# A change to a kernel

A Trainium2 kernel in Tile. Each change is traced through the code before it is run; then its result is given, and at the end why.

## The inputs

From the reference program:

~~~python
D_MODEL = 1024
BATCH = 1
SEQ = 1024
DEPTH = 1
PLE_DIM = 256
SB_HEADS = 8
SB_HEAD_DIM = 64
SB_WIDTH = SB_HEADS * SB_HEAD_DIM
SB_BLOCK = 128
ML_HEADS = 4
ML_HEAD_DIM = 128
ML_WIDTH = ML_HEADS * ML_HEAD_DIM
ML_CHUNK = 128
CONV_WIDTH = 4
PEER_HEADS = 8
PEER_KEYS = 128
PEER_EXPERTS = PEER_KEYS * PEER_KEYS
PEER_QDIM = 256
PEER_HALF = PEER_QDIM // 2
PEER_TOPK = 16
PEER_BLOCK = 128
ALPHA = (2.0 * DEPTH) ** 0.25
BETA = (8.0 * DEPTH) ** -0.25
LN_EPS = 1e-5
IN_SIZES = (SB_WIDTH, SB_WIDTH, SB_WIDTH, ML_WIDTH, ML_WIDTH, ML_WIDTH, ML_WIDTH, ML_HEADS, ML_HEADS, D_MODEL, D_MODEL)
IN_WIDTH = sum(IN_SIZES)
kernel_name = 'hybrid_stickbreak_mlstm_peer_deepnorm'
_first_inputs = setup_inputs
~~~

The reference program's inputs, by name, type and shape:

~~~text
x: float32 [1, 1024, 1024]
p: float32 [1, 1, 1024, 256]
ln0_g: float32 [1024]
ln0_b: float32 [1024]
w_in: float32 [1, 1024, 5640]
b_igate: float32 [1, 4]
b_fgate: float32 [1, 4]
conv_w: float32 [1, 4, 1024]
conv_b: float32 [1, 1024]
w_branch_sb: float32 [1, 512, 1024]
w_branch_ml: float32 [1, 512, 1024]
w_out: float32 [1, 1024, 1024]
ln1_g: float32 [1, 1024]
ln1_b: float32 [1, 1024]
peer_wq: float32 [1, 1024, 2048]
peer_k1: float32 [1, 128, 128]
peer_k2: float32 [1, 128, 128]
peer_u: float32 [1, 16384, 1024]
peer_v: float32 [1, 16384, 1024]
w_ple_gate: float32 [1, 1024, 1024]
w_ple: float32 [1, 256, 1024]
ln2_g: float32 [1, 1024]
ln2_b: float32 [1, 1024]
~~~

## The kernel

This version passes the check below. Parts that the changes do not touch are left out, as marked.

~~~python
import math
from contextlib import ExitStack
from itertools import chain
import concourse.bass as bass
import concourse.tile as tile
from concourse import mybir
from concourse._compat import with_exitstack
from concourse.masks import make_identity
F32 = mybir.dt.float32
F32R = mybir.dt.float32r
U32 = mybir.dt.uint32
U16 = mybir.dt.uint16
AF = mybir.ActivationFunctionType
OP = mybir.AluOpType
AX = mybir.AxisListType
D = 1024
S = 1024
P = 128
NTB = S // P
NH = 8
NM = 4
NE = 16384
ALPHA = 2.0 ** 0.25
LN_EPS = 1e-5
NEG = -(2.0 ** 100)
LOW = -3.0e38
ROW_US = 1.7
CD = 20
ED = 1
RANKS = [(0, 0, 1, 16), (16, 1, 2, 8), (24, 2, 3, 5), (29, 3, 4, 4), (33, 4, 5, 3), (36, 5, 8, 2), (42, 8, 16, 1)]
NC50 = 50
BLOCKS = [(0, 1), (2, 3, 4), (5, 6, 7)]
DENSE = (7, 3, 4)
OFF = (0, 256, 0)
DOFF = 256
SLOTS = 5
W = 384
TABLES = {AF.Exp: "natural_log_exp_and_others", AF.Ln: "natural_log_exp_and_others",
          AF.Sigmoid: "sigmoid_and_others", AF.Gelu: "gelu_and_others"}
class Merge:
    def __init__(self, *gens):
        self.live = [[0.0, i, g] for i, g in enumerate(gens)]
    def __iter__(self):
        now = 0.0
        while self.live:
            e = min(self.live, key=lambda x: x[:2])
            try:
                e[0] += next(e[2])
            except StopIteration:
                self.live.remove(e)
                continue
            t = min(x[0] for x in self.live)
            yield max(0.0, t - now)
            now = max(now, t)
class Stream:
    def __init__(self, load, ahead):
        self.items, self.load, self.ahead = [], load, ahead
        self.n, self.out = 0, []
    def get(self, ap):
        assert self.items[self.n] is ap
        while len(self.out) < len(self.items) and len(self.out) <= self.n + self.ahead:
            self.out.append(self.load(self.items[len(self.out)]))
        self.n += 1
        return self.out[self.n - 1]
@with_exitstack
def body(ctx: ExitStack, tc: tile.TileContext, a, out):
    nc = tc.nc
    sb = ctx.enter_context(tc.tile_pool(name="sb", bufs=1))
    ps = ctx.enter_context(tc.tile_pool(name="ps", bufs=1, space=bass.MemoryType.PSUM))
    dr = ctx.enter_context(tc.tile_pool(name="dr", bufs=1, space=bass.MemoryType.DRAM))
    vec, pe, pool, dma = nc.vector, nc.tensor, nc.gpsimd, nc.sync
    def order(after, before, kind=mybir.DependencyClass.NoSync):
        tc.add_manual_dep(after.ins, before.ins.name,
                          mybir.DependencyInfo(kind, mybir.DependencyReason.DATA), reason="order")
    class Chain:
        def __init__(self, depth):
            self.depth, self.past = depth, []
        def __getattr__(self, op):
            def f(*args, **kw):
                x = getattr(vec, op)(*args, **kw)
                self.past.append(x)
                if len(self.past) > self.depth:
                    order(x, self.past.pop(0), mybir.DependencyClass.Sync)
                return x
            return f
    class Act:
        table = load = None
        used = []
        switches = 0
        def activation(self, o, i, f, **kw):
            want = TABLES.get(f)
            if want and want != self.table:
                self.load, self.table = nc.scalar.preload_act_table_set(want), want
                self.switches += 1
                for x in self.used:
                    order(self.load, x)
                self.used = []
            x = nc.scalar.activation(o, i, f, **kw)
            if want:
                order(x, self.load)
                self.used.append(x)
        def loose(self, o, i, f):
            x = nc.scalar.activation(o, i, f)
            if self.table not in (None, TABLES[f]):
                order(nc.scalar.preload_act_table_set(self.table), x)
        def copy(self, o, i):
            nc.scalar.activation(o, i, AF.Copy)
    act = Act()
    def T(shape, dt, tag, bufs=1):
        return sb.tile(shape, dt, name=tag, tag=tag, bufs=bufs)
    def PT(tag, shape=(P, 512)):
        return ps.tile(list(shape), F32, name=tag, tag=tag, bufs={"g": 4, "z": 2, "m": 2}[tag])
    def big(name, shape):
        return sb.tile(list(shape), F32, name=name, tag="big", bufs=1)
    def c6(name, shape=(P, 4, W)):
        return sb.tile(list(shape), F32, name=name, tag="c6", bufs=2)
    def c4(name, shape=(P, D)):
        return sb.tile(list(shape), F32, name=name, tag="c4", bufs=7)
    def c2(name, shape=(P, 512)):
        return sb.tile(list(shape), F32, name=name, tag="c2", bufs=12)
# ... lines 121 to 128 left out
    tmp = c2("tmp")
    pool.affine_select(tmp[:, :P], zero[:, :P], pattern=[[-1, P]], compare_op=OP.is_gt, fill=NEG, base=0,
                       channel_multiplier=1)
    maskz = T([P, P], F32R, "maskz")
    vec.tensor_copy(maskz, tmp[:, :P])
    tmp = c2("tmp")
    pool.affine_select(tmp[:, :P], zero[:, :P], pattern=[[1, P]], compare_op=OP.is_ge, fill=NEG, base=0,
                       channel_multiplier=-1)
    maskm = T([P, P], F32R, "maskm")
# ... lines 138 to 140 left out
    iota50 = T([P, NC50], F32, "iota50")
    pool.iota(iota50, pattern=[[1, NC50]], base=0, channel_multiplier=0, allow_small_or_imprecise_dtypes=True)
    iota128 = T([P, P], F32, "iota128")
    pool.iota(iota128, pattern=[[1, P]], base=0, channel_multiplier=0, allow_small_or_imprecise_dtypes=True)
    convw = T([P, 8, 4], F32, "convw")
    dma.dma_start(convw, a["convw"])
    convb = T([P, 8], F32, "convb")
    dma.dma_start(convb, a["convb"])
    bif = T([64, 1], F32, "bif")
    dma.dma_start(bif[0:NM], a["b_i"])
    dma.dma_start(bif[32:32 + NM], a["b_f"])
    k12 = T([P, 2, P], F32, "k12")
    dma.dma_start(k12, a["k12"])
    def load_piece(ap):
        wf = T([P] + list(ap.shape[1:]), F32, "wf", 8)
        dma.dma_start(wf, ap)
        return wf
    stream = Stream(load_piece, 4)
    def resident(t, w=W):
        return lambda pc: t[:, 2 * pc:2 * pc + 2, :w]
    def gemm(unit, other, blocks, evac, wide, width):
        npc = len(unit)
        acc = [PT("g") for _ in blocks]
        for pc in range(npc):
            w = stream.get(unit[pc])
            o = other(pc)
            for n, b in enumerate(blocks):
                c = slice(b * P, (b + 1) * P)
                for kk in range(2):
                    first, last = pc == 0 and kk == 0, pc == npc - 1 and kk == 1
                    if wide:
                        pe.matmul(acc[n], o[:, kk, c], w[:, kk, :], start=first, stop=last)
                    else:
                        pe.matmul(acc[n][:, :width], w[:, kk, c], o[:, kk, :], start=first, stop=last)
            us = len(blocks) * 8 * (width * 0.4167 + 3) * 1e-3
            if pc < npc - 1:
                yield us
        for n in range(len(acc)):
            evac(n, acc[n])
        yield us
    def load_ln(i):
        r = []
        for n in "gb":
            src = a[f"ln{i}_{n}"]
            t = c4(f"ln{n}_")
            dma.dma_start(t, bass.AP(tensor=src.tensor, offset=src.offset, ap=[[0, P], [1, D]]))
            r.append(t)
        return r
    def layer_norm(xs, g, b):
        n = len(xs)
        st = T([P, 3, 2, 6], F32, "st", 2)
        mv = T([P, 3, 2], F32, "mv", 2)
        for i, xt in enumerate(xs):
            for c in range(2):
                vec.bn_stats(st[:, i, c, :], xt[:, c * 512:(c + 1) * 512])
            vec.bn_aggr(mv[:, i, :], st[:, i])
        r = T([P, 3, 3], F32, "rs", 2)
        ve, r0, r1 = (r[:, i, :n] for i in range(3))
        vec.tensor_scalar(ve, mv[:, :n, 1], LN_EPS, None, op0=OP.add)
        vec.tensor_scalar(r0.bitcast(U32), ve.bitcast(U32), 1, 0x7fffff00, op0=OP.logical_shift_right,
                          op1=OP.bitwise_xor)
        vec.tensor_scalar(r0, r0, 2.0 ** -65.5675, None, op0=OP.mult)
        for _ in range(3):
            vec.tensor_tensor(r1, r0, r0, op=OP.mult)
            vec.tensor_tensor(r1, r1, ve, op=OP.mult)
            vec.tensor_scalar(r1, r1, -0.5, 1.5, op0=OP.mult, op1=OP.add)
            vec.tensor_tensor(r0, r0, r1, op=OP.mult)
        for i, xt in enumerate(xs):
            vec.scalar_tensor_tensor(xt, xt, mv[:, i, 0:1], g, op0=OP.subtract, op1=OP.mult)
        for i, xt in enumerate(xs):
            vec.scalar_tensor_tensor(xt, xt, r[:, 1, i:i + 1], b, op0=OP.mult, op1=OP.add)
            yield i
    def transpose_to(xt, xT, b):
        for q in range(2):
            pt = PT("m")
            for k in range(4):
                pe.transpose(pt[:, k * P:(k + 1) * P], xt[:, (4 * q + k) * P:(4 * q + k + 1) * P], ident)
            c = (slice(None), slice(4 * q, 4 * q + 4), slice(b * P, (b + 1) * P))
            act.copy(xT[c], pt.rearrange("p (k t) -> p k t", k=4))
    h1Ts = T([P, 8, SLOTS * P], F32, "h1T")
    halo = T([P, 8, 3], F32, "halo")
    vec.memset(halo, 0.0)
    Cst = []
    for h in range(NM):
        t = T([P, 129], F32, f"C{h}")
        vec.memset(t, 0.0)
        Cst.append(t)
    mprev = T([NM, 1], F32, "mprev")
    vec.memset(mprev, 0.0)
    h0d = dr.tile([S, D], F32, name="h0d")
    h1d = dr.tile([S, D], F32, name="h1d")
    kTd = dr.tile([4, P, S], F32, name="kTd")
    vSd = dr.tile([4, P, NTB, P], F32, name="vSd")
    gated = [dr.tile([16, P, len(b) * P], F32, name=f"gated{i}") for i, b in enumerate(BLOCKS)]
    ogd = dr.tile([NTB, P, 512], F32, name="ogd")
    based = dr.tile([S, D], F32, name="based")
    ND = len(DENSE)
    Gd = dr.tile([ND, 8, 2, P, 64, 16], F32, name="Gd")
    def units(name):
        ap = a[name]
        return [[ap[u, pc] for pc in range(ap.shape[1])] for u in range(ap.shape[0])]
    plan = []
    def planned(name, order=None):
        us = units(name)
        r = []
        for u in (range(len(us)) if order is None else order):
            stream.items += us[u]
            r.append(us[u])
        return r
    for i, blk in enumerate(BLOCKS):
        q = {"main": planned("wmain", (3, 4, 6, 1, 2, 0, 5)), "gate": planned("wgate"), "sb": planned("wbsb"),
             "ml": planned("wbml"), "out": planned("wout"), "q": planned("wq"), "ple": []}
        for u in range(2):
            q["ple"].append((planned("wpg", (u,))[0], planned("wple", (u,))[0]))
        plan.append(q)
    experts = [(a["uE"][e], a["v"][e * P:(e + 1) * P, :]) for e in range(P)]
    stream.items += [x for e in experts for x in e]
    class Blk:
        pass
    blks = []
    for i, tbs in enumerate(BLOCKS):
        o = Blk()
        o.i, o.tbs, o.n, o.w, o.t0, o.q = i, tbs, len(tbs), len(tbs) * P, tbs[0] * P, plan[i]
        o.h1T = h1Ts[:, :, OFF[i]:OFF[i] + o.w]
        blks.append(o)
    def pre(o):
        g, b = load_ln(0)
        o.big = big("hcy", (P, 3, 8, W))
        o.hT, o.cqk, o.yT = (o.big[:, i] for i in range(3))
        for j in range(o.n):
            xt = c4("xt")
            r = slice(o.t0 + j * P, o.t0 + (j + 1) * P)
            dma.dma_start(xt, a["x"][r, :])
            for _ in layer_norm([xt], g, b):
                yield 4.0
            dma.dma_start(h0d[r, :], xt)
            transpose_to(xt, o.hT, j)
            yield 3.0
    def project(o):
        w, t0, hT = o.w, o.t0, o.hT
        rh = resident(hT, w)
        wiff = c2("wiff", (P, 8, 64))
        vec.memset(wiff[:, :, :36], 0.0)
        for c in range(2):
            dma.dma_start(wiff[:, :, 32 * c:32 * c + 4], a["wif"][:, :, 4 * c:4 * c + 4])
        pg = PT("m")
        for k in range(8):
            pe.matmul(pg[:36, :w], wiff[:, k, :36], hT[:, k, :w], start=k == 0, stop=k == 7)
        o.g = T([36, W], F32, "ifg", 1)[:, :w]
        F = slice(32, 32 + NM)
        fl = c2("fl")[:, :w]
        vec.tensor_scalar(o.g[0:NM], pg[0:NM, :w], bif[0:NM], None, op0=OP.add)
        vec.tensor_scalar(o.g[F], pg[F, :w], bif[F], None, op0=OP.add)
        act.activation(fl[F], o.g[F], AF.Abs)
        act.activation(fl[F], fl[F], AF.Exp, scale=-1.0)
        act.activation(fl[F], fl[F], AF.Ln, bias=1.0)
        vec.scalar_tensor_tensor(o.g[F], o.g[F], 0.0, fl[F], op0=OP.min, op1=OP.subtract)
        yield 24 * w * 0.42e-3
        o.qT = c6("qT")
        o.vx = T([P, 3, NM, 129], F32, "vx", 1)
        vec.memset(o.vx[:, :, :, 128:129], 1.0)
        def ev_conv(m, p_):
            raw = c2("raw")
            vec.tensor_copy(raw[:, 0:3], halo[:, m, :])
            act.activation(raw[:, 3:3 + w], p_[:, :w], AF.Copy)
            vec.tensor_copy(halo[:, m, :], raw[:, w:w + 3])
            y = c2("cy")[:, :w]
            act.activation(y, raw[:, 3:3 + w], AF.Identity, bias=convb[:, m:m + 1], scale=convw[:, m, 0:1])
            for j in range(1, 4):
                vec.scalar_tensor_tensor(y, raw[:, 3 - j:3 - j + w], convw[:, m, j:j + 1], y,
                                         op0=OP.mult, op1=OP.add)
            sg = c2("csg")[:, :w]
            act.activation(sg, y, AF.Sigmoid)
            vec.scalar_tensor_tensor(o.cqk[:, m, :w], y, 1.0 if m < 4 else 128.0 ** -0.5, sg,
                                     op0=OP.mult, op1=OP.mult)
        wm = o.q["main"]
        yield from gemm(wm[0], rh, range(4), ev_conv, False, w)
        yield from gemm(wm[1], rh, range(4), lambda m, p_: ev_conv(m + 4, p_), False, w)
        def stored(dst, n, func=AF.Copy):
            def f(m, p_):
                t = c2("stored")[:, :n]
                act.activation(t, p_[:, :n], func)
                d = dst(m)
                dma.dma_start(d, t if len(d.shape) == 2 else t.rearrange("p (a b) -> p a b", a=4))
            return f
        tb = o.tbs
        yield from gemm(wm[2], rh, range(o.n), stored(lambda n: ogd[tb[n]], 512, AF.Sigmoid), True, 512)
        yield from gemm(wm[3], rh, range(4), stored(lambda m: kTd[m, :, t0:t0 + w], w), False, w)
        yield from gemm(wm[4], rh, range(o.n), stored(
            lambda n: vSd[:, :, tb[n], :].rearrange("a p d -> p a d"), 512), True, 512)
        yield from gemm(wm[5], rh, range(4), lambda m, p_: act.activation(o.qT[:, m, :w], p_[:, :w], AF.Copy),
                        False, w)
        o.stored = stored
    def values(o):
        yield from gemm(o.q["main"][6], resident(o.hT, o.w), range(o.n), lambda n, p_: act.activation(
            o.vx[:, n, :, 0:128], p_.rearrange("p (h d) -> p h d", h=NM), AF.Copy), True, 512)
    def gates(o):
        rh = resident(o.hT, o.w)
        for i in range(4):
            yield from gemm(o.q["gate"][i], rh, range(4),
                            o.stored(lambda m, i=i: gated[o.i][i * 4 + m], o.w), False, o.w)
    def attention(o):
        o.os = c6("osT")
        kl = o.t0 + o.w
        work = []
        for pr in range(4):
            for j in range(o.n):
                for e in range(2):
                    nb = o.tbs[j] + 1
                    cs = [(4, nb - 4), (0, 4)] if nb > 4 else [(0, nb)]
                    row = {"pr": pr, "j": j, "e": e, "nb": nb, "carry": 0.0, "done": [], "n": len(cs)}
                    work += [(row, lo, n, i == 0) for i, (lo, n) in enumerate(cs)]
        kv = {}
        def load(pr):
            kt = c4("kt")
            dma.dma_start(kt[:, :kl], kTd[pr, :, :kl])
            vt = c4("vt", (P, NTB, P))
            dma.dma_start(vt[:, :kl // P, :], vSd[pr, :, :kl // P, :])
            kv[pr] = kt, vt
        load(0)
        live = {}
        def s1(k):
            row, lo, n, first = work[k]
            pr, w = row["pr"], n * P
            if pr + 1 not in kv and pr < 3:
                load(pr + 1)
            rows = slice(row["e"] * 64, row["e"] * 64 + 64)
            tsl = slice(row["j"] * P, (row["j"] + 1) * P)
            pz = PT("z")
            pe.matmul(pz[:, :w], o.qT[rows, pr, tsl], kv[pr][0][rows, lo * P:lo * P + w], start=True, stop=True)
            if first:
                pe.matmul(pz[:, w - P:w], identr, maskz, start=False, stop=True, skip_group_check=True)
            sp = c2("asp")[:, :w]
            act.activation(sp, pz[:, :w], AF.Abs, scale=0.125)
# ... lines 375 to 379 left out
        def s2(k):
            row = work[k][0]
            pz, sp, rt = live[k]
            vec.tensor_tensor_scan(sp[:, ::-1], sp[:, ::-1], rt[:, ::-1], row["carry"], OP.add, OP.add)
            row["carry"] = sp[:, 0:1]
            vec.scalar_tensor_tensor(rt, pz, 0.125, sp, op0=OP.mult, op1=OP.subtract)
            act.activation(rt, rt, AF.Exp)
        def s3(k):
            row, lo, n, first = work[k]
            rt = live.pop(k)[2]
            pw = PT("m")
            for s in range(n):
                pe.transpose(pw[:, s * P:(s + 1) * P], rt[:, s * P:(s + 1) * P], ident)
            wT = c2("awT")
            act.copy(wT[:, :n * P], pw[:, :n * P])
            row["done"].append((lo, n, wT))
# ... lines 396 to 409 left out
        N = len(work)
# ... lines 411 to 420 left out
    def mlstm(o):
        li, lf, cqk, vx = o.g[0:NM], o.g[32:32 + NM], o.cqk, o.vx
        for j in range(o.n):
# ... lines 424 to 426 left out
            R = c2("mR", (P, 4, P))
            bcum, M, nM = (R[0:NM, i, :] for i in (1, 2, 3))
            R = R[0:68, 0, :]
            vec.memset(R, 0.0)
            G = R[0:NM, :]
# ... lines 432 to 463 left out
            E = c2("mE", (P, NM, P))
# ... lines 465 to 476 left out
            for hp in range(2):
# ... lines 478 to 492 left out
                for e in range(2):
                    h = 2 * hp + e
                    pe.matmul(pC[:, e, :], kn[:, h, :], vx[:, j, h, :], start=True, stop=True)
                for e in range(2):
                    h = 2 * hp + e
# ... lines 498 to 500 left out
            dn = T([P, NM], F32, "mdn", 2)
            act.activation(dn, nd[:, :, 128], AF.Abs)
            vec.tensor_tensor(dn, dn, ae[:, 1, :], op=OP.max)
            vec.reciprocal(dn, dn)
# ... lines 505 to 510 left out
            for h in range(NM):
                pe.transpose(po[:, h * P:(h + 1) * P], om[:, h, :], ident)
            act.activation(cqk[:, 0:4, tsl], po.rearrange("p (k t) -> p k t", k=4), AF.Copy)
            yield 2.0
    def branch(o):
        w = o.w
        yT = o.yT
        for br, src in enumerate((o.os, o.cqk)):
            for u in range(2):
                def ev(m, p_):
                    gt = c2("gtl")[:, :w]
                    dma.dma_start(gt, gated[o.i][8 * br + u * 4 + m])
                    act.activation(gt, gt, AF.Sigmoid)
                    yt = yT[:, u * 4 + m, :w]
                    if br == 0:
                        vec.tensor_tensor(yt, p_[:, :w], gt, op=OP.mult)
                    else:
                        vec.tensor_tensor(gt, p_[:, :w], gt, op=OP.mult)
                        vec.tensor_tensor(yt, yt, gt, op=OP.add)
                yield from gemm(o.q["sb" if br == 0 else "ml"][u], resident(src, w),
                                range(4), ev, False, w)
        mx = [c4("mx") for _ in range(o.n)]
        for j in range(o.n):
            dma.dma_start(mx[j], h0d[o.t0 + j * P:o.t0 + (j + 1) * P, :])
        g, b = load_ln(1)
        wo = [[stream.get(p) for p in o.q["out"][u]] for u in range(2)]
        for n in range(o.n):
            for u in range(2):
                acc = PT("g")
                for k in range(8):
                    pe.matmul(acc, yT[:, k, n * P:(n + 1) * P], wo[u][k // 2][:, k % 2, :],
                              start=k == 0, stop=k == 7)
                c = slice(u * 512, (u + 1) * 512)
                vec.scalar_tensor_tensor(mx[n][:, c], mx[n][:, c], ALPHA, acc, op0=OP.mult, op1=OP.add)
                yield 7.0
            for _ in layer_norm([mx[n]], g, b):
                dma.dma_start(h1d[o.t0 + n * P:o.t0 + (n + 1) * P, :], mx[n])
                transpose_to(mx[n], o.h1T, n)
                yield 1.0
    def keys(o):
        w = o.w
        r1 = resident(o.h1T, w)
        o.VI = [(T([P, 2, NH, 16], F32, "V", 3), T([P, 2, NH, 16], U16, "I", 3)) for _ in range(o.n)]
        def ev_q(u):
            def f(m, p_):
                hh = u * 4 + m
                head, half = hh // 2, hh % 2
                q = c2("pq")[:, :w]
                act.activation(q, p_[:, :w], AF.Copy)
                psc = PT("m")
                for j in range(o.n):
                    pe.matmul(psc[:, j * P:(j + 1) * P], q[:, j * P:(j + 1) * P], k12[:, half, :],
                              start=True, stop=True)
                sc = c2("sc", (P, 4, P))
                act.activation(sc[:, :o.n], psc[:, :w].rearrange("p (j n) -> p j n", j=o.n), AF.Copy)
                for j in range(o.n):
                    V, I = o.VI[j]
                    v, i = V[:, half, head, :], I[:, half, head, :]
                    vec.max(v[:, 0:8], sc[:, j, :])
                    vec.max_index(i[:, 0:8], v[:, 0:8], sc[:, j, :])
                    vec.match_replace(sc[:, j, :], v[:, 0:8], sc[:, j, :], LOW)
                    vec.max(v[:, 8:16], sc[:, j, :])
                    vec.max_index(i[:, 8:16], v[:, 8:16], sc[:, j, :])
            return f
        for u in range(4):
            yield from gemm(o.q["q"][u], r1, range(4), ev_q(u), False, w)
    def embed(o):
        r1 = resident(o.h1T, o.w)
        pTf = c4("pTf", (P, 2, 512))[:, :, :o.w]
        dma.dma_start(pTf, a["pT"][:, :, o.t0:o.t0 + o.w])
        for u in range(2):
            c = slice(u * 512, (u + 1) * 512)
            gs = [c2("gs") for _ in range(o.n)]
            yield from gemm(o.q["ple"][u][0], r1, range(o.n),
                            lambda n, p_: act.activation(gs[n], p_, AF.Sigmoid), True, 512)
            def ev_p(n, p_):
                r = slice(o.t0 + n * P, o.t0 + (n + 1) * P)
                h = c2("h1p")
                dma.dma_start(h, h1d[r, c])
                vec.tensor_tensor(gs[n], gs[n], p_, op=OP.mult)
                vec.scalar_tensor_tensor(h, h, ALPHA, gs[n], op0=OP.mult, op1=OP.add)
                dma.dma_start(based[r, c], h)
            yield from gemm(o.q["ple"][u][1], lambda pc: pTf, range(o.n), ev_p, True, 512)
    chosen = {}
    cvec, evec = Chain(CD), Chain(ED)
    def choose(o, tbs):
        for tb in tbs:
            j = tb - o.tbs[0]
            V, I = o.VI[j]
            t4 = c2("top", (P, 4, P))
            fI = t4[:, 0:2, :].rearrange("p a (h k) -> p a h k", h=NH)
            ts = t4[:, 2, :].rearrange("p (h k) -> p h k", h=NH)
# ... lines 603 to 607 left out
            for of, a0, a1, nb in RANKS:
                na = a1 - a0
                for dst, src in ((cv, V), (ci, fI)):
                    d = dst[:, :, of:of + na * nb]
                    if na == 1:
                        cvec.tensor_tensor(d, src[:, 0, :, a0:a1].to_broadcast([P, NH, nb]), src[:, 1, :, 0:nb],
                                          op=OP.add)
                    elif nb == 1:
                        cvec.tensor_tensor(d, src[:, 0, :, a0:a1], src[:, 1, :, 0:1].to_broadcast([P, NH, na]),
                                          op=OP.add)
                    else:
                        cvec.tensor_tensor(d.rearrange("p h (a b) -> p h a b", b=nb),
                                          src[:, 0, :, a0:a1, None].to_broadcast([P, NH, na, nb]),
                                          src[:, 1, :, None, 0:nb].to_broadcast([P, NH, na, nb]), op=OP.add)
            yield 2.0
            pos = T([P, NH, 16], U32, "pos", 1)
# ... lines 624 to 634 left out
            for h in range(NH):
                eq = c4("eq", (P, 16, NC50))
                cvec.tensor_tensor(eq, iota50[:, None, :].to_broadcast([P, 16, NC50]),
                                  fp[:, h, :, None].to_broadcast([P, 16, NC50]), op=OP.is_equal)
                cvec.tensor_tensor(eq, eq, ci[:, h, None, :].to_broadcast([P, 16, NC50]), op=OP.mult)
                cvec.tensor_reduce(idf[:, h, :], eq, axis=AX.X, op=OP.add)
                yield 2.6
            vidx = T([P, P], U32, "vidx", 5)
            cvec.tensor_copy(vidx, idf.rearrange("p h k -> p (h k)"))
            gt = T([P, NH, 16], F32, "gt", 5)
            cvec.tensor_tensor(gt, ts, ts[:, :, 0:1].to_broadcast([P, NH, 16]), op=OP.subtract)
            act.loose(gt, gt, AF.Exp)
            sm = T([P, NH], F32, "sm", 1)
            cvec.tensor_reduce(sm, gt, axis=AX.X, op=OP.add)
            cvec.reciprocal(sm, sm)
            cvec.tensor_tensor(gt, gt, sm[:, :, None].to_broadcast([P, NH, 16]), op=OP.mult)
            if tb in DENSE:
                yield from spread(DENSE.index(tb), vidx, gt)
            else:
                chosen[tb] = vidx, gt
                ex.add(tb)
                yield 1.0
    def spread(d, vidx, gt):
        sel = T([P, 3, P], F32, "sel", 1)
        f = c2("self", (P, 2, P))
        ii = c2("seli", (P, 2, P)).bitcast(U32)
        vec.tensor_scalar(ii[:, 0], vidx, 7, None, op0=OP.logical_shift_right)
        vec.tensor_scalar(ii[:, 1], vidx, 127, None, op0=OP.bitwise_and)
        vec.tensor_copy(f, ii)
        pt = PT("m", (P, 4, P))
        pe.transpose(pt[:, 0], f[:, 0], ident)
        pe.transpose(pt[:, 1], f[:, 1], ident)
        pe.transpose(pt[:, 2], gt.rearrange("p h k -> p (h k)"), ident)
        act.copy(sel, pt[:, 0:3])
        yield 2.0
        for q in range(8):
            st = [c4("stage", (P, 64, 16)) for _ in range(2)]
            for t in range(q * 16, q * 16 + 16, 4):
                A, B = (c2(n, (P, 4, P)) for n in ("ohA", "ohB"))
                pg = PT("z", (P, 4, P))
                for k in range(4):
                    c = slice(t + k, t + k + 1)
                    vec.tensor_scalar(A[:, k], iota128, sel[:, 0, c], sel[:, 2, c], op0=OP.is_equal, op1=OP.mult)
                    pool.tensor_scalar(B[:, k], iota128, sel[:, 1, c], None, op0=OP.is_equal)
                    pe.matmul(pg[:, k], B[:, k], A[:, k], start=True, stop=True)
                for i in range(2):
                    act.copy(st[i][:, :, t % 16:t % 16 + 4],
                             pg[:, :, i * 64:(i + 1) * 64].rearrange("p k i -> p i k"))
                yield 2.0
            for i in range(2):
                dma.dma_start(Gd[d, q, i], st[i])
    def dense():
        w = ND * P
        acc = [[PT("g"), PT("g")], [PT("g"), PT("g")], [PT("z"), PT("z")]]
        gp = big("gp", (P, 3, 8 * ND, 8, 16))
        todo = []
        def back(e, y, wv):
            for d in range(ND):
                for c in range(2):
                    pe.matmul(acc[d][c], y[:, d * P:(d + 1) * P], wv[:, c * 512:(c + 1) * 512],
                              start=e == 0, stop=e == P - 1)
        for e in range(P):
            r = e // 8 % 3
            if e % 8 == 0:
                i, k = divmod(e, 64)
                dma.dma_start(gp[:, r], Gd[:, :, i, :, k:k + 8, :].rearrange("d q p i t -> p (d q) i t"))
            wu = stream.get(experts[e][0])
            wv = stream.get(experts[e][1])
            pu = PT("m")
            for k in range(8):
                pe.matmul(pu[:, :w], wu[:, k, :], h1Ts[:, k, DOFF:DOFF + w], start=k == 0, stop=k == 7)
            y = c2("y")[:, :w]
            act.activation(y, pu[:, :w], AF.Gelu)
            y3 = y.rearrange("p (a t) -> p a t", t=16)
            vec.tensor_tensor(y3, y3, gp[:, r, :, e % 8, :], op=OP.mult)
            todo.append((e, y, wv))
            if len(todo) > 1:
                back(*todo.pop(0))
            yield 10.4
        back(*todo.pop(0))
        g, b = load_ln(2)
        hs = []
        for d, tb in enumerate(DENSE):
            h = c4("accd")
            dma.dma_start(h, based[tb * P:(tb + 1) * P, :])
            for c in range(2):
                cs = slice(c * 512, (c + 1) * 512)
                vec.tensor_tensor(h[:, cs], h[:, cs], acc[d][c], op=OP.add)
            hs.append(h)
        for d in layer_norm(hs, g, b):
            dma.dma_start(out[DENSE[d] * P:(DENSE[d] + 1) * P, :], hs[d])
            yield 1.0
    K = 6
    class Experts:
        def __init__(self):
            self.todo, self.ready, self.gens = [], [], []
            self.e = self.v = None
            self.fifo = []
        def add(self, tb):
            self.todo.append(tb)
        def row(self, idx, s, use):
            vr = T([P, D], F32, "vr", K)
            pool.indirect_dma_start(out=vr, out_offset=None, in_=use[0],
                                    in_offset=bass.IndirectOffsetOnAxis(ap=idx[:, s:s + 1], axis=0))
            self.fifo.append((vr, use[1]))
            while len(self.fifo) >= K:
                self.pop()
        def pop(self):
            vr, f = self.fifo.pop(0)
            f(vr)
        def flush(self):
            while self.fifo:
                self.pop()
        def first(self, tb):
            vidx, gt = chosen[tb]
            w = T([P, P], F32, "w", 2)
            h = c4("h1r")
            dma.dma_start(h, h1d[tb * P:(tb + 1) * P, :])
            for s in range(P):
                self.row(vidx, s, (a["u"], lambda vr, s=s: evec.scalar_tensor_tensor(
                    vr, vr, 1.0, h, op0=OP.mult, op1=OP.mult, accum_out=w[:, s:s + 1])))
                yield ROW_US
            self.flush()
            self.ready.append((tb, w, vidx, gt))
        def second(self, tb, w, vidx, gt):
            act.loose(w, w, AF.Gelu)
            vec.tensor_tensor(w, w, gt.rearrange("p h k -> p (h k)"), op=OP.mult)
            acc = c4("acc")
            dma.dma_start(acc, based[tb * P:(tb + 1) * P, :])
# ... lines 764 to 787 left out
    ex = Experts()
    def main():
        yield from pre(blks[0])
        for i, o in enumerate(blks):
# ... lines 792 to 815 left out
def _pieces(w):
    k, n = w.shape
    return w.reshape(k // 256, 2, P, n // 512, 512).transpose(3, 0, 2, 1, 4)
# ... lines 819 to 846 left out
def _np_stack(parts):
    import numpy as np
    return np.stack(parts, axis=1)
def kernel(**inputs):
# ... lines 851 to 855 left out
    for name, v in layout({k: np.asarray(v) for k, v in inputs.items()}).items():
        v = np.ascontiguousarray(v)
        arrays[f"in_{name}_dram"] = v
        aps[name] = nc.dram_tensor(f"in_{name}_dram", v.shape, mybir.dt.from_np(v.dtype), kind="ExternalInput").ap()
    out = nc.dram_tensor("out_0_dram", (S, D), F32, kind="ExternalOutput").ap()
# ... lines 861 to 865 left out
~~~

## The check

Each version is built for the chip and then run in the instruction-level simulator with its race detector on. The run must end, and the outputs must be finite and agree with the reference within bounds. A version can fail by a data race, a semaphore race, a deadlock, NaN or inf, wrong values, a read of memory that it has not written, or a refusal by the build. The simulator fills memory that was never written with NaN and refuses most reads of bytes that still belong to an earlier tile. Tile gives a tile its slot at its first write; tiles of one tag take their slots in the order in which the code first writes them, while other ready work may be reordered; a deadlock over slots is found when the kernel is built.

## Change 1, to the kernel above

~~~diff
--- before.py
+++ after.py
@@ -27,11 +27,14 @@
 ROW_US = 1.7
 CD = 20
 ED = 1
+K = 6
 RANKS = [(0, 0, 1, 16), (16, 1, 2, 8), (24, 2, 3, 5), (29, 3, 4, 4), (33, 4, 5, 3), (36, 5, 8, 2), (42, 8, 16, 1)]
 NC50 = 50
 BLOCKS = [(0, 1), (2, 3, 4), (5, 6, 7)]
 DENSE = (7, 3, 4)
 OFF = (0, 256, 0)
+FAST = {0}
+FASTQ = {0}
 DOFF = 256
 SLOTS = 5
 W = 384
@@ -53,13 +56,16 @@
             yield max(0.0, t - now)
             now = max(now, t)
 class Stream:
-    def __init__(self, load, ahead):
-        self.items, self.load, self.ahead = [], load, ahead
-        self.n, self.out = 0, []
+    def __init__(self, load, split, ahead):
+        self.items, self.load, self.split, self.ahead = [], load, split, ahead
+        self.n, self.raw, self.out = 0, [], []
     def get(self, ap):
-        assert self.items[self.n] is ap
-        while len(self.out) < len(self.items) and len(self.out) <= self.n + self.ahead:
-            self.out.append(self.load(self.items[len(self.out)]))
+        assert self.items[self.n][0] is ap
+        while len(self.out) < len(self.items) and len(self.out) <= self.n + 1:
+            while len(self.raw) < len(self.items) and len(self.raw) <= self.n + self.ahead:
+                self.raw.append(self.load(self.items[len(self.raw)][0]))
+            i = len(self.out)
+            self.out.append(self.split(self.raw[i]) if self.items[i][1] else [self.raw[i]])
         self.n += 1
         return self.out[self.n - 1]
 @with_exitstack
@@ -151,13 +157,40 @@
     dma.dma_start(bif[32:32 + NM], a["b_f"])
     k12 = T([P, 2, P], F32, "k12")
     dma.dma_start(k12, a["k12"])
+    def split(src, hi, lo):
+        act.activation(hi, src, AF.Copy)
+        vec.tensor_tensor(lo, src, hi, op=OP.subtract)
     def load_piece(ap):
         wf = T([P] + list(ap.shape[1:]), F32, "wf", 8)
         dma.dma_start(wf, ap)
         return wf
-    stream = Stream(load_piece, 4)
-    def resident(t, w=W):
-        return lambda pc: t[:, 2 * pc:2 * pc + 2, :w]
+    def split_piece(wf):
+        hl = [T([P, 2, 512], F32R, "wf", 8) for _ in range(2)]
+        split(wf, *hl)
+        return hl
+    stream = Stream(load_piece, split_piece, 4)
+    def mm(o, l, r, first, last):
+        if len(l) == 1:
+            pe.matmul(o, l[0], r[0], start=first, stop=last)
+        else:
+            pe.matmul(o, l[0], r[0], start=first, stop=False)
+            pe.matmul(o, l[0], r[1], start=False, stop=False)
+            pe.matmul(o, l[1], r[0], start=False, stop=last)
+    class Plain:
+        def __init__(self, t):
+            self.t = t
+        def put(self, q, c, src):
+            act.copy(self.t[:, 4 * q:4 * q + 4, c], src)
+        def __call__(self, pc):
+            return [self.t[:, 2 * pc:2 * pc + 2, :]]
+    class Halves:
+        def __init__(self):
+            self.hl = [[T([P, 4, 2 * P], F32R, "vr", K) for _ in range(2)] for _ in range(2)]
+        def put(self, q, c, src):
+            split(src, self.hl[0][q][:, :, c], self.hl[1][q][:, :, c])
+        def __call__(self, pc):
+            i = pc % 2 * 2
+            return [t[pc // 2][:, i:i + 2, :] for t in self.hl]
     def gemm(unit, other, blocks, evac, wide, width):
         npc = len(unit)
         acc = [PT("g") for _ in blocks]
@@ -169,9 +202,9 @@
                 for kk in range(2):
                     first, last = pc == 0 and kk == 0, pc == npc - 1 and kk == 1
                     if wide:
-                        pe.matmul(acc[n], o[:, kk, c], w[:, kk, :], start=first, stop=last)
+                        mm(acc[n], [t[:, kk, c] for t in o], [t[:, kk, :] for t in w], first, last)
                     else:
-                        pe.matmul(acc[n][:, :width], w[:, kk, c], o[:, kk, :], start=first, stop=last)
+                        mm(acc[n][:, :width], [t[:, kk, c] for t in w], [t[:, kk, :] for t in o], first, last)
             us = len(blocks) * 8 * (width * 0.4167 + 3) * 1e-3
             if pc < npc - 1:
                 yield us
@@ -215,8 +248,7 @@
             pt = PT("m")
             for k in range(4):
                 pe.transpose(pt[:, k * P:(k + 1) * P], xt[:, (4 * q + k) * P:(4 * q + k + 1) * P], ident)
-            c = (slice(None), slice(4 * q, 4 * q + 4), slice(b * P, (b + 1) * P))
-            act.copy(xT[c], pt.rearrange("p (k t) -> p k t", k=4))
+            xT.put(q, slice(b * P, (b + 1) * P), pt.rearrange("p (k t) -> p k t", k=4))
     h1Ts = T([P, 8, SLOTS * P], F32, "h1T")
     halo = T([P, 8, 3], F32, "halo")
     vec.memset(halo, 0.0)
@@ -240,21 +272,21 @@
         ap = a[name]
         return [[ap[u, pc] for pc in range(ap.shape[1])] for u in range(ap.shape[0])]
     plan = []
-    def planned(name, order=None):
+    def planned(name, order=None, fast=False):
         us = units(name)
         r = []
         for u in (range(len(us)) if order is None else order):
-            stream.items += us[u]
+            stream.items += [(p, fast) for p in us[u]]
             r.append(us[u])
         return r
     for i, blk in enumerate(BLOCKS):
-        q = {"main": planned("wmain", (3, 4, 6, 1, 2, 0, 5)), "gate": planned("wgate"), "sb": planned("wbsb"),
-             "ml": planned("wbml"), "out": planned("wout"), "q": planned("wq"), "ple": []}
+        q = {"main": planned("wmain", (3, 4, 6, 1, 2, 0, 5), i in FAST), "gate": planned("wgate", None, i in FAST), "sb": planned("wbsb"),
+             "ml": planned("wbml"), "out": planned("wout"), "q": planned("wq", None, i in FASTQ), "ple": []}
         for u in range(2):
-            q["ple"].append((planned("wpg", (u,))[0], planned("wple", (u,))[0]))
+            q["ple"].append((planned("wpg", (u,), i in FASTQ)[0], planned("wple", (u,))[0]))
         plan.append(q)
     experts = [(a["uE"][e], a["v"][e * P:(e + 1) * P, :]) for e in range(P)]
-    stream.items += [x for e in experts for x in e]
+    stream.items += [(x, False) for e in experts for x in e]
     class Blk:
         pass
     blks = []
@@ -262,11 +294,13 @@
         o = Blk()
         o.i, o.tbs, o.n, o.w, o.t0, o.q = i, tbs, len(tbs), len(tbs) * P, tbs[0] * P, plan[i]
         o.h1T = h1Ts[:, :, OFF[i]:OFF[i] + o.w]
+        o.h1 = Plain(o.h1T)
         blks.append(o)
     def pre(o):
         g, b = load_ln(0)
         o.big = big("hcy", (P, 3, 8, W))
-        o.hT, o.cqk, o.yT = (o.big[:, i] for i in range(3))
+        o.hT, o.cqk, o.yT = (o.big[:, i, :, :o.w] for i in range(3))
+        o.hT = Halves() if o.i in FAST else Plain(o.hT)
         for j in range(o.n):
             xt = c4("xt")
             r = slice(o.t0 + j * P, o.t0 + (j + 1) * P)
@@ -278,14 +312,18 @@
             yield 3.0
     def project(o):
         w, t0, hT = o.w, o.t0, o.hT
-        rh = resident(hT, w)
+        rh = hT
         wiff = c2("wiff", (P, 8, 64))
         vec.memset(wiff[:, :, :36], 0.0)
         for c in range(2):
             dma.dma_start(wiff[:, :, 32 * c:32 * c + 4], a["wif"][:, :, 4 * c:4 * c + 4])
+        wif = [wiff]
+        if o.i in FAST:
+            wif = [T([P, 8, 64], F32R, "c2", 12) for _ in range(2)]
+            split(wiff[:, :, :36], *[t[:, :, :36] for t in wif])
         pg = PT("m")
         for k in range(8):
-            pe.matmul(pg[:36, :w], wiff[:, k, :36], hT[:, k, :w], start=k == 0, stop=k == 7)
+            mm(pg[:36, :w], [t[:, k, :36] for t in wif], [t[:, k % 2, :] for t in hT(k // 2)], k == 0, k == 7)
         o.g = T([36, W], F32, "ifg", 1)[:, :w]
         F = slice(32, 32 + NM)
         fl = c2("fl")[:, :w]
@@ -332,10 +370,10 @@
                         False, w)
         o.stored = stored
     def values(o):
-        yield from gemm(o.q["main"][6], resident(o.hT, o.w), range(o.n), lambda n, p_: act.activation(
+        yield from gemm(o.q["main"][6], o.hT, range(o.n), lambda n, p_: act.activation(
             o.vx[:, n, :, 0:128], p_.rearrange("p (h d) -> p h d", h=NM), AF.Copy), True, 512)
     def gates(o):
-        rh = resident(o.hT, o.w)
+        rh = o.hT
         for i in range(4):
             yield from gemm(o.q["gate"][i], rh, range(4),
                             o.stored(lambda m, i=i: gated[o.i][i * 4 + m], o.w), False, o.w)
@@ -527,13 +565,15 @@
                     else:
                         vec.tensor_tensor(gt, p_[:, :w], gt, op=OP.mult)
                         vec.tensor_tensor(yt, yt, gt, op=OP.add)
-                yield from gemm(o.q["sb" if br == 0 else "ml"][u], resident(src, w),
+                yield from gemm(o.q["sb" if br == 0 else "ml"][u], Plain(src[:, :, :w]),
                                 range(4), ev, False, w)
         mx = [c4("mx") for _ in range(o.n)]
         for j in range(o.n):
             dma.dma_start(mx[j], h0d[o.t0 + j * P:o.t0 + (j + 1) * P, :])
         g, b = load_ln(1)
-        wo = [[stream.get(p) for p in o.q["out"][u]] for u in range(2)]
+        if o.i in FASTQ:
+            o.h1 = Halves()
+        wo = [[stream.get(p)[0] for p in o.q["out"][u]] for u in range(2)]
         for n in range(o.n):
             for u in range(2):
                 acc = PT("g")
@@ -545,11 +585,11 @@
                 yield 7.0
             for _ in layer_norm([mx[n]], g, b):
                 dma.dma_start(h1d[o.t0 + n * P:o.t0 + (n + 1) * P, :], mx[n])
-                transpose_to(mx[n], o.h1T, n)
+                transpose_to(mx[n], o.h1, n)
                 yield 1.0
     def keys(o):
         w = o.w
-        r1 = resident(o.h1T, w)
+        r1 = o.h1
         o.VI = [(T([P, 2, NH, 16], F32, "V", 3), T([P, 2, NH, 16], U16, "I", 3)) for _ in range(o.n)]
         def ev_q(u):
             def f(m, p_):
@@ -575,7 +615,7 @@
         for u in range(4):
             yield from gemm(o.q["q"][u], r1, range(4), ev_q(u), False, w)
     def embed(o):
-        r1 = resident(o.h1T, o.w)
+        r1 = o.h1
         pTf = c4("pTf", (P, 2, 512))[:, :, :o.w]
         dma.dma_start(pTf, a["pT"][:, :, o.t0:o.t0 + o.w])
         for u in range(2):
@@ -590,7 +630,7 @@
                 vec.tensor_tensor(gs[n], gs[n], p_, op=OP.mult)
                 vec.scalar_tensor_tensor(h, h, ALPHA, gs[n], op0=OP.mult, op1=OP.add)
                 dma.dma_start(based[r, c], h)
-            yield from gemm(o.q["ple"][u][1], lambda pc: pTf, range(o.n), ev_p, True, 512)
+            yield from gemm(o.q["ple"][u][1], lambda pc: [pTf], range(o.n), ev_p, True, 512)
     chosen = {}
     cvec, evec = Chain(CD), Chain(ED)
     def choose(o, tbs):
@@ -649,18 +689,20 @@
             cvec.reciprocal(sm, sm)
             cvec.tensor_tensor(gt, gt, sm[:, :, None].to_broadcast([P, NH, 16]), op=OP.mult)
             if tb in DENSE:
-                yield from spread(DENSE.index(tb), vidx, gt)
+                yield from spread(tb, vidx, gt)
             else:
                 chosen[tb] = vidx, gt
                 ex.add(tb)
                 yield 1.0
-    def spread(d, vidx, gt):
+    def spread(tb, vidx, gt):
+        d = DENSE.index(tb)
         sel = T([P, 3, P], F32, "sel", 1)
         f = c2("self", (P, 2, P))
         ii = c2("seli", (P, 2, P)).bitcast(U32)
         vec.tensor_scalar(ii[:, 0], vidx, 7, None, op0=OP.logical_shift_right)
         vec.tensor_scalar(ii[:, 1], vidx, 127, None, op0=OP.bitwise_and)
         vec.tensor_copy(f, ii)
+        last = tb in BLOCKS[-1]
         pt = PT("m", (P, 4, P))
         pe.transpose(pt[:, 0], f[:, 0], ident)
         pe.transpose(pt[:, 1], f[:, 1], ident)
@@ -675,7 +717,13 @@
                 for k in range(4):
                     c = slice(t + k, t + k + 1)
                     vec.tensor_scalar(A[:, k], iota128, sel[:, 0, c], sel[:, 2, c], op0=OP.is_equal, op1=OP.mult)
-                    pool.tensor_scalar(B[:, k], iota128, sel[:, 1, c], None, op0=OP.is_equal)
+                    if last and k > 1:
+                        act.activation(B[:, k], iota128, AF.Abs, bias=sel[:, 1, c], scale=-1.0)
+                    else:
+                        pool.tensor_scalar(B[:, k], iota128, sel[:, 1, c], None, op0=OP.is_equal)
+                if last:
+                    act.activation(B[:, 2:4], B[:, 2:4], AF.Relu, bias=1.0, scale=-1.0)
+                for k in range(4):
                     pe.matmul(pg[:, k], B[:, k], A[:, k], start=True, stop=True)
                 for i in range(2):
                     act.copy(st[i][:, :, t % 16:t % 16 + 4],
@@ -698,8 +746,8 @@
             if e % 8 == 0:
                 i, k = divmod(e, 64)
                 dma.dma_start(gp[:, r], Gd[:, :, i, :, k:k + 8, :].rearrange("d q p i t -> p (d q) i t"))
-            wu = stream.get(experts[e][0])
-            wv = stream.get(experts[e][1])
+            wu = stream.get(experts[e][0])[0]
+            wv = stream.get(experts[e][1])[0]
             pu = PT("m")
             for k in range(8):
                 pe.matmul(pu[:, :w], wu[:, k, :], h1Ts[:, k, DOFF:DOFF + w], start=k == 0, stop=k == 7)
@@ -724,7 +772,6 @@
         for d in layer_norm(hs, g, b):
             dma.dma_start(out[DENSE[d] * P:(DENSE[d] + 1) * P, :], hs[d])
             yield 1.0
-    K = 6
     class Experts:
         def __init__(self):
             self.todo, self.ready, self.gens = [], [], []
~~~

### Trace

1. The diff, in order.
- `K = 6` becomes global; `FAST = {0}` and `FASTQ = {0}` are new.
- `Stream` gains `split`, `raw` and items of `(ap, fast)`; `get` returns a list. Tag `wf`, 8 slots.
- `split`, `split_piece`, `mm`, `Plain` and `Halves` are new; `resident` goes. `Halves` uses tag `vr`, 6 slots.
- `gemm` calls `mm` on lists; `transpose_to` calls `xT.put`.
- `planned` marks block 0's `wmain`, `wgate`, `wq` and `wpg` as fast.
- `pre`, `project`, `values`, `gates`, `branch`, `keys` and `embed` use the wrappers; `project` adds two F32R tiles in tag `c2`.
- `spread` takes `tb`; for block 2 it builds two of four one-hot columns on ScalarE, and the matmuls move to a second loop.
- `dense` takes `[0]`; the inner `K = 6` goes.

2. Do list lengths always match in `mm`? Its branch looks only at `len(l)`. Block 0's `main` and `gate` pieces are fast and `o.hT` is `Halves()`: two and two. `wq` and `wpg` are fast under `i in FASTQ`, and `branch` sets `o.h1 = Halves()` under that same test. `wbsb` and `wbml` are slow against `Plain`. `wple` is slow against `[pTf]`. Blocks 1 and 2 are one and one throughout. `wif` has two entries exactly when `o.i in FAST`. Every pairing agrees.

3. Slots of `wf` at the start. `get` with n=0 loads raw0 to raw4 (five slots), then splits piece 0: h0, l0 (seven), then h1 (eight), then l1, a ninth tile. raw0's readers are the two instructions of `split`, which wait for nothing later, so raw0's slot goes to l1.
A middle trip, n: the live tiles are raw n+1 to n+4, h/l n, h/l n+1, which is 4+2+2 = 8. h/l n−1 were read by matmuls written before this `get`. It fits exactly, and the wait is on earlier work.

4. `branch` holds eight `wout` pieces at once: `wo = [[stream.get(p)[0] ...`. Could the prefetch form a cycle? With pieces o0 to o7, the get of o4 loads q0, and the get of o7 loads q3 and splits q0. Tile order is o0..o7, q0..q3, h0, l0. q0..q3 need four of the o slots, and h0 and l0 need two more, all freed by `wo` matmuls written later. Those matmuls need `yT`, a `g` bank and the o pieces; their evacuation needs `mx`. None needs q0 or its halves. The split's ScalarE and VectorE instructions carry no manual order (`want` is None for `AF.Copy`, and `vec` is not a `Chain`), so other ready work can go ahead of them. At the last pieces, `len(self.out) < len(self.items)` stops the outer loop and `len(self.raw) < len(self.items)` the inner one. No cycle is found.

5. `vr` slots. `o.hT = Halves()` gives four tiles; `o.h1 = Halves()` gives four more: eight over six. The second set is first written by `transpose_to` in `branch`. Are the first set's readers written earlier? The stream's assertion forces the order main, gate, sb, and `values` takes main's last unit, so project, values and gates precede branch's gets. The first set is released by work that stands earlier.

6. Expert rows against the `h1` halves. While `keys` and `embed` still need four slots, two remain, and `row` defers its use until `len(self.fifo) >= K`. Must row 2's gather wait on something behind itself? It needs row 0's slot or a half's. Row 0's use reads `vr`, `h` and `w`, with only an `evec` order to the previous such use; it does not depend on row 2. The halves' readers depend on stream pieces and PSUM, not on rows. Where `choose` and `ex` stand in `main` is left out; neither order gives a cycle from the printed lines.

7. Indices of `Halves`. The tile is [P, 4, 256]; `put(q, c, src)` writes `[:, :, c]` with c = 0:128 or 128:256, since block 0 has two blocks. `src` is [P, 4, 128]. Call pc=0: tile 0, rows 0:2; pc=1: tile 0, 2:4; pc=3: tile 1, 2:4. This matches `Plain`'s 2pc:2pc+2 of eight. In `project`, k=7 gives `hT(3)` and row 1, which is right. All 256 columns are written before `project` or `keys` reads them.

8. Operand legality in `split`. In `put`, ScalarE reads PSUM and writes SBUF; VectorE then reads PSUM `src` and SBUF `hi`. The Trainium skill's PSUM page allows a VectorE instruction one PSUM tensor input, and there is one. Do both engines read the bank at once? `lo` reads `hi`, so the subtraction follows the copy, and Tile orders same-bank pairs. The F32R halves are both written by instructions with an F32R output, as `maskz` is by `tensor_copy`.

9. Accumulation. In `mm` only the first product has `start=first`; the next two have `start=False` and the last `stop=last`. Each `acc[n]` and `pg` is one group in its own tile, so the bank's written-bits are cleared once and the rest adds. Values: hi·hi + hi·lo + lo·hi drops only lo·lo, the product of two rounding remainders. If F32R keeps about 12 bits, that is near 2^-24 of a product. The Trainium skill does not give F32R's width, so key ranking keeps a small numerical risk.

10. `wif` halves: only `[:, :, :36]` is split, and only `[:, k, :36]` is read. `wiff` has those columns from the memset and the DMAs. No NaN enters. Tag `c2` has 12 slots; three tiles here plus `fl` are few.

11. Piece shape: `_pieces` gives [P, 2, 512] per piece, equal to `split_piece`'s tiles at 4 KiB. `vr` stays at 4 KiB with six slots. `[P, 8, 64]` is 2 KiB, the `c2` size. No tag grows.

12. Narrowed views: `o.cqk` and `o.yT` now end at `o.w`. `ev_conv` writes `:w`, `mlstm` writes `tsl`, and `branch` reads `Plain(src[:, :, :w])`. `mlstm`'s hidden lines are left out. Block 0's `h1Ts` columns 0:256 are no longer written in block 0; `dense` reads 256:640, written by block 1 and by block 2's tb 7. The printed readers of block 0 use `o.h1`.

13. `spread` for tb=7. Columns 2 and 3: `AF.Abs` with scale −1 and bias `sel[:, 1, c]` gives |sel − iota|, then `Relu` with scale −1 and bias 1 gives 1 where equal, else 0. Integers below 128 are exact. Is the table right? The Trainium skill's ScalarE page puts relu and abs in every set, so skipping `TABLES` is safe. The `Relu` over `B[:, 2:4]` comes after both `Abs` writes, and each matmul reads a `B[:, k]` already written. Every column of `pg` is still started and stopped once.

14. Forecast: no fault follows from the printed lines. The riskiest new access is the q0 split queued behind eight held `wout` pieces in tag `wf`; the `wo` matmuls free those slots without needing the split. Residual risk lies in F32R accuracy and the omitted `main`. A pass is expected.

Verdict before the run: it passes the check (chance of passing: 80 in 100).

### Result

The version passed the check.

## Why change 1 passed

A near version was refused by the build:

~~~text
AssertionError: matmul output free dimension mismatch: expected 384 (rhs free dimension), but got 256
  line 842, in main: yield from branch(o)
  line 568, in branch: yield from gemm(o.q["sb" if br == 0 else "ml"][u], Plain(src),
  line 207, in gemm: mm(acc[n][:, :width], [t[:, kk, c] for t in w], [t[:, kk, :] for t in o], first, last)
  line 174, in mm: pe.matmul(o, l[0], r[0], start=first, stop=last)
~~~

From that version to this one:

~~~diff
--- before.py
+++ after.py
@@ -566,5 +566,5 @@
                         vec.tensor_tensor(gt, p_[:, :w], gt, op=OP.mult)
                         vec.tensor_tensor(yt, yt, gt, op=OP.add)
-                yield from gemm(o.q["sb" if br == 0 else "ml"][u], Plain(src),
+                yield from gemm(o.q["sb" if br == 0 else "ml"][u], Plain(src[:, :, :w]),
                                 range(4), ev, False, w)
         mx = [c4("mx") for _ in range(o.n)]
~~~

Rule, from the message: outside FP8 DoubleRow, which streams 2 moving elements per output column, a matmul's output free size must equal that of the moving operand.

The old `resident(src, w)` cut each operand with `:w`. `Plain.__call__` returns `self.t[:, 2 * pc:2 * pc + 2, :]`, so the cut must now be made before `Plain` is built.

For block 0, `BLOCKS[0]` has two entries and `o.w` is 256, while `c6("osT")` has shape `(P, 4, W)`, with W = 384. `gemm` still writes `acc[n][:, :width]` with width 256. In the passing version, `Plain(src[:, :, :w])` makes the moving operand 256 wide.

The near version passed `Plain(src)`. Its message, "expected 384 ... but got 256", is that pair: 384 from `osT`, 256 from `acc[n]`. That is block 0 at `br == 0`, since `o.cqk`, the operand of `br == 1`, is already cut in `pre`: `(o.big[:, i, :, :o.w] for i in range(3))`. Blocks 1 and 2 have w = 384, where the uncut tile fits.

The other operands are cut elsewhere: `o.hT` by that same line, `h1Ts[:, :, OFF[i]:OFF[i] + o.w]`, and `pTf` by `[:, :, :o.w]`. `Halves` tiles are `2 * P` = 256 wide, used only for block 0.

The trace in hindsight. Step 12 comes nearest to what decided it: it quotes `Plain(src[:, :, :w])`, but only as one narrowed view. It does not say that `osT` stays 384 wide against a 256-wide output in block 0, and step 14 ranks the `wf` prefetch as riskiest instead. No step's conclusion is false. Step 6 has one slip: in `first`, `w` is not read by the row's use but written, as `accum_out=w[:, s:s + 1]`; this changes nothing in its argument. Steps 6, 12 and 14 lean partly on the omitted `main` or `mlstm`; step 9's F32R width is a guess. The pass settles the slot doubts of steps 3 to 6 for this build, and the accuracy doubt of step 9 against the check's bounds; neither is shown on the chip, which was not run.

To carry over. When a helper that sliced operands to a working width is replaced by a wrapper that returns its tensor whole, follow each operand to its allocation and compare its width with the matmul output for the block narrower than the allocation.
